# A change to a kernel

A Trainium2 kernel in Tile for eight cores. Each change is traced through the code before it is run; then its result is given, and at the end why.

## The inputs

From the reference program:

~~~python
D_MODEL = 1024
BATCH = 1
SEQ = 256
DEPTH = 2
HEAD_DIM = 64
MLA_HEADS = 4
MLA_Q_LORA = 256
MLA_KV_LORA = 128
MLA_NOPE = 64
MLA_ROPE = 32
MLA_V = 64
DIL_HEADS = 6
DIL_PATTERNS = ((128, 1), (512, 4), (2048, 16))
NSA_HEADS = 6
NSA_KV_GROUPS = 2
NSA_CMP_BLOCK = 32
NSA_CMP_STRIDE = 16
NSA_CMP_HIDDEN = 256
NSA_SEL_BLOCK = 64
NSA_TOP_N = 16
NSA_WINDOW = 512
Q_BLOCK = 128
MIX_WIDTH = (MLA_HEADS + DIL_HEADS + NSA_HEADS) * HEAD_DIM
D_FF = ((8 * D_MODEL // 3 + 255) // 256) * 256
ROPE_THETA = 10000.0
LN_EPS = 1e-5
RMS_EPS = 1e-6
NEG_INF = -1e30
FORCE_SCORE = 1e4
IN_SPLITS = (
    MLA_Q_LORA, MLA_KV_LORA, MLA_ROPE,
    DIL_HEADS * HEAD_DIM, DIL_HEADS * HEAD_DIM, DIL_HEADS * HEAD_DIM,
    NSA_HEADS * HEAD_DIM,
) + (NSA_KV_GROUPS * HEAD_DIM,) * 6 + (NSA_HEADS * 3,)
IN_WIDTH = sum(IN_SPLITS)
kernel_name = 'hybrid_mla_dilated_nsa_macaron_deepnorm'
_drawn_inputs = setup_float32
def setup_float32(seed: int = 0) -> dict:
    key = jax.random.key(0)
    k = jax.random.split(key, 14)
    beta = (8 * DEPTH) ** -0.25
    def nrm(kk, shape, scale):
        return jax.random.normal(kk, shape, jnp.float32) * scale
    return {
        'x': nrm(k[0], (BATCH, SEQ, D_MODEL), 1.0),
        'ffn_w_in': nrm(k[1], (DEPTH, 2, D_MODEL, 2 * D_FF), D_MODEL ** -0.5),
        'ffn_w_out': nrm(k[2], (DEPTH, 2, D_FF, D_MODEL), beta * D_FF ** -0.5),
        'ln_gain': 1.0 + nrm(k[3], (DEPTH, 3, D_MODEL), 0.02),
        'ln_bias': nrm(k[4], (DEPTH, 3, D_MODEL), 0.02),
        'w_in': nrm(k[5], (DEPTH, D_MODEL, IN_WIDTH), D_MODEL ** -0.5),
        'w_out': nrm(k[6], (DEPTH, MIX_WIDTH, D_MODEL), beta * MIX_WIDTH ** -0.5),
        'mla_q_norm': 1.0 + nrm(k[7], (DEPTH, MLA_Q_LORA), 0.02),
        'mla_kv_norm': 1.0 + nrm(k[8], (DEPTH, MLA_KV_LORA), 0.02),
        'mla_w_uq': nrm(k[9], (DEPTH, MLA_Q_LORA, MLA_HEADS * (MLA_NOPE + MLA_ROPE)), MLA_Q_LORA ** -0.5),
        'mla_w_ukv': nrm(k[10], (DEPTH, MLA_KV_LORA, MLA_HEADS * (MLA_NOPE + MLA_V)), MLA_KV_LORA ** -0.5),
        'nsa_cmp_pos': nrm(k[11], (DEPTH, 2, NSA_CMP_BLOCK, HEAD_DIM), 0.1),
        'nsa_cmp_w1': nrm(k[12], (DEPTH, 2, NSA_CMP_BLOCK * HEAD_DIM, NSA_CMP_HIDDEN),
                          (NSA_CMP_BLOCK * HEAD_DIM) ** -0.5),
        'nsa_cmp_w2': nrm(k[13], (DEPTH, 2, NSA_CMP_HIDDEN, HEAD_DIM), NSA_CMP_HIDDEN ** -0.5),
    }
def setup_float32(seed=0):
    import zlib
    import numpy as np
    out = dict(_drawn_inputs(seed))
    spreads = {}
    factors = {'mla_q_norm': 8.0, 'mla_kv_norm': 8.0, 'nsa_cmp_pos': 7.023}
    for name, (base, spread) in spreads.items():
        noise = np.random.default_rng([zlib.crc32(name.encode()), seed]).standard_normal(out[name].shape)
        drawn = base * np.exp(spread * noise) if base else spread * noise
        out[name] = __import__('jax').numpy.asarray(drawn.astype(out[name].dtype))
    for name, factor in factors.items():
        out[name] = (out[name] * factor).astype(out[name].dtype)
    return out
def setup_inputs():
    return {k: jnp.asarray(v).astype(jnp.bfloat16) for k, v in setup_float32(0).items()}
~~~

## The kernel

This version passes the check below. Parts that the changes do not touch are left out, as marked.

~~~python
import numpy as np
import ml_dtypes
import concourse.bass as bass
from concourse import mybir
BF = mybir.dt.bfloat16
F32 = mybir.dt.float32
H = mybir.dt.float16
ACT = mybir.ActivationFunctionType
OP = mybir.AluOpType
AX = mybir.AxisListType
ENG = mybir.EngineType
NC = 8
S = 256
D = 1024
T = 32
U = 16
HID = 352
MT = ((0, 128), (128, 128), (256, 96))
NEG = -1e30
ALPHA = 4.0 ** 0.25
GROUPS = [list(range(NC))]
SET_LN = "natural_log_exp_and_others"
SET_TANH = "exp_and_others"
def input_shard_spec():
    return {
        "ffn_w_out": (None, None, ("core_a", "core_b", "hbm"), None),
        "nsa_cmp_w1": (None, "hbm", None, ("core_a", "core_b")),
        "nsa_cmp_pos": (None, "hbm", None, None),
    }
def _const_tables():
    r64 = np.zeros((128, 128), np.float32)
    r32 = np.zeros((128, 128), np.float32)
    for m in range(128):
        d = m % 64
        if d < 32:
            r64[m + 32, m] = -1.0
        else:
            r64[m - 32, m] = 1.0
        d = m % 32
        if d < 16:
            r32[m + 16, m] = -1.0
        else:
            r32[m - 16, m] = 1.0
    sel = np.zeros((128, 128), np.float32)
# ... lines 45 to 88 left out
def kernel(tc, ins, outs):
    with (
        tc.sbuf_pool(name="wts", bufs=1) as wp,
        tc.sbuf_pool(name="fw", bufs=2) as fwp,
        tc.sbuf_pool(name="act", bufs=2) as ap_,
        tc.sbuf_pool(name="one", bufs=1) as one,
        tc.sbuf_pool(name="pk", bufs=3) as pk,
        tc.psum_pool(name="ps", bufs=7) as pp,
        tc.psum_pool(name="pw", bufs=1) as pw,
        tc.manual_schedule(),
    ):
        _body(tc, ins, outs, wp, fwp, ap_, one, pk, pp, pw)
def _body(tc, ins, outs, wp, fwp, ap_, one, pk, pp, pw):
# ... lines 102 to 112 left out
    def after(later, earlier):
        tc.add_manual_dep(
            later.ins,
            earlier.ins.name,
            mybir.DependencyInfo(mybir.DependencyClass.Sync, mybir.DependencyReason.DATA),
            reason="bulk load behind an exchange",
        )
    def ps(dt=F32, w=512):
        return pp.tile([128, w], dt, name="ps", tag="ps")
    nc.scalar.preload_act_table_set(SET_TANH)
    ident_t = wp.tile([128, 128], BF, name="ident")
    dma(out=ident_t[:], in_=ident_d[:, :])
    ident = ident_t[:]
    xn = wp.tile([128, 2, D], BF, name="xn")
    dma(out=xn[:], in_=x_d.rearrange("(a p) f -> p a f", p=128))
    def load_ffn(l, f, first=False):
        wi = fwp.tile([128, 8, 704], BF, name="wi")
        wo = fwp.tile([128, 3, D], BF, name="wo")
        src = ins["ffn_w_in"][l, f]
        insts = []
        n = 4 if first else 2
        q = 8 // n
        for h in range(n):
# ... lines 136 to 148 left out
    W = {}
    G = {}
    W[0, 0], _ = load_ffn(0, 0, True)
    xo_n = wp.tile([32, D], BF, name="xo_n")
    dma(out=xo_n[:], in_=x_d[bass.ds(pid * T, T), :])
    ftab = wp.tile([128, 4 * T + 16], F32, name="ftab")
    btab = wp.tile([128, 544], BF, name="btab")
    ct = wp.tile([128, 4, 128], BF, name="ct")
    rows = wp.tile([102, 128], BF, name="rows")
# ... lines 158 to 161 left out
    posr = wp.tile([32, 128], BF, name="posr")
# ... lines 163 to 171 left out
    def load_attn(l):
# ... lines 173 to 175 left out
        def ld(nm, c0, c1, n=2):
            t = wp.tile([128, 8, c1 - c0], BF, name=nm)
            q = 8 // n
            for h in range(n):
                insts.append(
                    dma(
                        out=t[:, q * h : q * h + q, :],
                        in_=wl[h * q * 128 : (h + 1) * q * 128, c0:c1].rearrange("(k p) f -> p k f", p=128),
                    )
                )
            a[nm] = t
        ld("wC", 1952, 2738, 4)
        ld("wB", 800, 1568, 4)
        ld("wD", 416, 800)
        ld("wE", 1568, 1952)
        ld("wA", 0, 416)
        a["w1"] = wp.tile([128, 16, 64], BF, name="w1")
        insts.append(dma(out=a["w1"][:], in_=ins["nsa_cmp_w1"][l, 0].rearrange("(j p) f -> p j f", p=128)))
        a["uk"] = wp.tile([128, 512], BF, name="uk")
        insts.append(dma(out=a["uk"][:], in_=ins["mla_w_ukv"][l]))
        a["uq"] = wp.tile([128, 2, 384], BF, name="uq")
        insts.append(dma(out=a["uq"][:], in_=ins["mla_w_uq"][l].rearrange("(k p) f -> p k f", p=128)))
        a["w2"] = wp.tile([64, 2, 4, 64], BF, name="w2")
        for v in range(2):
            insts.append(dma(out=a["w2"][:, v, :, :], in_=ins["nsa_cmp_w2"][l, v].rearrange("(q p) f -> p q f", p=64)))
        a["wo"] = wp.tile([128, 8, D], BF, name="awo")
# ... lines 202 to 211 left out
    eps_ln = wp.tile([128, 1], F32, name="eps_ln")
    eps_rms = wp.tile([128, 1], F32, name="eps_rms")
    nc.gpsimd.memset(eps_ln[:], 1e-5)
    nc.gpsimd.memset(eps_rms[:], 1e-6)
    ones = wp.tile([128, 4, 128], BF, name="ones")
# ... lines 217 to 219 left out
    identh = wp.tile([128, 128], H, name="identh")
    nc.vector.tensor_copy(identh[:], ident)
    qident = wp.tile([128, 128], BF, name="qident")
    nc.vector.tensor_scalar(qident[:], ident, 0.25, None, op0=OP.mult)
    xT = [ap_.tile([128, 8, 8, U], H, name=f"xT{h}") for h in range(2)]
    def x_chunk(kq):
        p_ = ps(BF, 1024)
        for c in range(2):
            for a in range(2):
                nc.tensor.transpose(
                    p_[:, c * 256 + a * 128 : c * 256 + a * 128 + 128],
                    xn[:, a, (2 * kq + c) * 128 : (2 * kq + c + 1) * 128],
                    ident,
                )
        src = p_[:, 0:512].rearrange("p (c r h t) -> p h r c t", c=2, h=2, t=U)
        nc.vector.tensor_copy(xT[0][:, :, 2 * kq : 2 * kq + 2, :], src[:, 0])
        nc.scalar.copy(xT[1][:, :, 2 * kq : 2 * kq + 2, :], src[:, 1])
    warm_t = wp.tile([128, 512], BF, name="warm")
    nc.gpsimd.memset(warm_t[:], 0.0)
    w_ = pw.tile([128, 512], F32, name="warm_ps")
    def warm(n):
        for _ in range(n):
            mm(w_[:], lhsT=warm_t[:, 0:128], rhs=warm_t[:], start=True, stop=True, skip_group_check=True)
    warm(14)
    class Exchange:
        def __init__(self, *dsts):
            self.dsts = dsts
            self.guard = tc.collective(replica_groups=GROUPS, shared_outs=list(dsts), sems=len(dsts))
            self.inc = {}
        def __enter__(self):
            self.cc = self.guard.__enter__()
            return self
        def __exit__(self, *exc):
            return self.guard.__exit__(*exc)
        def send(self, i, src, pattern="R p f -> S p R f", kind="repeat"):
            self.inc[i] = self.cc.remote_dma_broadcast_einops(
                self.dsts[i], src, remote_sem=self.cc.sems[i], **{kind: pattern}
            )
        def wait(self, i):
            self.cc.wait_inc(self.cc.sems[i], self.inc[i], acquire=[self.dsts[i]])
    def ffn(W_, xT, xo, l, j, mode, first=None, mid=None):
# ... lines 261 to 264 left out
        def f1(h, m, ks):
            if (h, m) not in f:
                if first:
                    b = f[1 - h, m][0] if (1 - h, m) in f else ps()
                    f[h, m] = (b, 256 * h)
                else:
                    f[h, m] = (ps(), 0)
            b, o = f[h, m]
# ... lines 273 to 283 left out
        def silu(h, m):
            n = MT[m][1]
            b, o = f[h, m]
            g, u = b[:n, o : o + 128], b[:n, o + 128 : o + 256]
            th = ap_.tile([128, 128], F32, name="th")
            nc.scalar.activation(th[:n, :], g, ACT.Tanh, scale=0.5)
            sg = ap_.tile([128, 128], F32, name="sg")
            nc.vector.scalar_tensor_tensor(sg[:n, :], th[:n, :], 1.0, g, op0=OP.add, op1=OP.mult)
            hid[h, m] = ap_.tile([128, 128], H, name=f"h{h}{m}")
            ev = nc.vector.tensor_tensor(hid[h, m][:n, :], sg[:n, :], u, op=OP.mult)
            if (h, m) == (0, 2):
                hid["ev"] = ev
# ... lines 296 to 310 left out
        def f2_send(h):
            snd = ap_.tile([128, 8, 8, U], H, name=f"snd{h}")
            for i in range(2):
                src = y[h][i][:].rearrange("p (c r t) -> p r c t", c=4, t=U)
                dst = snd[:, :, 4 * i : 4 * i + 4, :]
                ev = (nc.scalar.copy if i else nc.vector.tensor_copy)(dst, src)
            ex.send(h, snd[:].rearrange("p r c t -> p r (c t)"), "R p S f -> S p R f", "rearrange")
            fev.append(ev)
        def summed(r):
            z = ps()
            for i in range(8):
                mm(z[:, 0:128], lhsT=qident[:], rhs=r[:, i, :], start=(i == 0), stop=(i == 7))
            return z[:, 0:128].rearrange("p (c t) -> p c t", t=U)
        if mode == "attn":
            xhl = ap_.tile([128, 8, 2, T], H, name="xhl")
            xb, xl = xhl[:, :, 0, :], xhl[:, :, 1, :]
            hv = lambda t, h: t[:, :, h * U : (h + 1) * U]
        else:
            xb = ap_.tile([128, 2, 8, U], H, name="xb")
            xl = None
            hv = lambda t, h: t[:, h]
        rcv = [ap_.tile([128, 8, 8 * U], H, name=f"rcv{h}") for h in range(2)]
        views = [t[:] for t in rcv]
        if mode == "gather":
            dst = [ap_.tile([128, 8, 8, U], H, name=f"xT{h}") for h in range(2)]
            views += [t[:].rearrange("p r c t -> p r (c t)") for t in dst]
        elif mode == "out":
            dst = [wp.tile([128, 8, D], BF, name=f"oa{h}", tag="awo" if h else "wC") for h in range(2)]
            views += [t[:U] for t in dst]
        new = None if first else ap_.tile([128, 2, 8, U], F32, name="xo")
        with Exchange(*views) as ex:
            def send_x(h):
                if mode == "gather":
                    ex.send(2 + h, xb[:, h].rearrange("p c t -> p (c t)"))
                elif mode == "out":
                    ex.send(2 + h, finish_out(xb, h)[:])
            gens = [
                ln_stages(
                    (lambda h=h: summed(rcv[h])), xo, new, hv(xb, h), h, l, j, hv(xl, h) if xl is not None else None
                )
                for h in range(2)
            ]
            if first:
# ... lines 354 to 373 left out
                ex.wait(1)
                warm(2)
                z = ps()
                for h in range(2):
                    for i in range(8):
                        mm(z[:, h * 128 : h * 128 + 128], lhsT=qident[:], rhs=rcv[h][:, i, :], start=(i == 0), stop=(i == 7))
                v = lambda t: t.rearrange("p c (h t) -> p h c t", h=2)
                gen = ln_full(z, xo_box[0], v(xb), l, j, v(xl))
                next(gen)
                warm(5)
                next(gen)
                new = next(gen)
            else:
                for m in range(3):
                    f1(0, m, range(8))
# ... lines 389 to 403 left out
                next(gens[0])
                warm(2)
                next(gens[0])
                warm(1)
                next(gens[1])
                warm(2)
                next(gens[0])
                if mode == "gather":
                    send_x(0)
                next(gens[1])
                if mode != "out":
                    warm(3 if mode == "gather" else 6)
                    if mode == "attn":
                        next(gens[0])
                else:
                    send_x(0)
                next(gens[1])
# ... lines 421 to 430 left out
        if mode == "out":
            for h in range(2):
                dma(out=out[0].rearrange("(r h t) f -> h t r f", h=2, t=U)[h], in_=dst[h][:U])
            return
        return new, xhl if mode == "attn" else None, dst if mode == "gather" else None, [hid["ev"]] + fev
    lnev = []
    def ln_full(z, xo, xb, l, j, want_lo=None):
        def hct(ap):
            return ap.rearrange("p (h c t) -> p h c t", h=2, t=U)
        zf = ap_.tile([128, 256], F32, name="zf")
        zz = ap_.tile([128, 4, 8, U], BF, name="zz")
# ... lines 442 to 457 left out
        def bc(ap):
            return ap.rearrange("p (h t) -> p h t", t=U).unsqueeze(2).broadcast_to([128, 2, 8, U])
        msq = ap_.tile([128, T], F32, name="msq")
        var = ap_.tile([128, T], F32, name="var")
        rstd = ap_.tile([128, T], F32, name="rstd")
        xc = ap_.tile([128, 2, 8, U], F32, name="xc")
# ... lines 464 to 473 left out
        nc.vector.tensor_tensor(xc[:], xc[:], bc(rstd[:]), op=OP.mult)
        lnev.append(nc.vector.tensor_tensor(xb, xc[:], bb, op=OP.add))
        yield
        xo_n = ap_.tile([128, 2, 8, U], F32, name="xo")
        nc.vector.tensor_tensor(xo_n[:], xc[:], bb, op=OP.add)
        if want_lo is not None:
            nc.vector.tensor_tensor(want_lo, xo_n[:], xb, op=OP.subtract)
        yield xo_n
    def ln_stages(z, xo, xo_n, xb, h, l, j, want_lo=None):
        zf = ap_.tile([128, 8, U], F32, name=f"zf{h}")
        zz = ap_.tile([128, 8, 2, U], BF, name=f"zz{h}")
# ... lines 485 to 497 left out
        msq = ap_.tile([128, U], F32, name=f"msq{h}")
        var = ap_.tile([128, U], F32, name=f"var{h}")
        rstd = ap_.tile([128, U], F32, name=f"rstd{h}")
        nc.scalar.activation(msq[:], st[:, 0:U], ACT.Square)
        xc = ap_.tile([128, 8, U], F32, name=f"xc{h}")
# ... lines 503 to 506 left out
        nc.scalar.activation(rstd[:], var[:], ACT.Exp, scale=-0.5)
        i = (l * 3 + j) * 8
        gb = gains[:, i : i + 8].unsqueeze(2).broadcast_to([128, 8, U])
        bb = gains[:, 48 + i : 56 + i].unsqueeze(2).broadcast_to([128, 8, U])
        nc.vector.tensor_tensor(xc[:], xc[:], gb, op=OP.mult)
        yield
        nc.vector.tensor_tensor(xc[:], xc[:], rstd[:].unsqueeze(1).broadcast_to([128, 8, U]), op=OP.mult)
        lnev.append(nc.vector.tensor_tensor(xb, xc[:], bb, op=OP.add))
        yield
        nc.vector.tensor_tensor(xo_n[:, h], xc[:], bb, op=OP.add)
        if want_lo is not None:
            nc.vector.tensor_tensor(want_lo, xo_n[:, h], xb, op=OP.subtract)
        yield
    def ln_mid(z, xo, l, j):
        xb = ap_.tile([128, 2, 8, U], H, name="xb")
        dst = [ap_.tile([128, 8, 8, U], H, name=f"xT{h}") for h in range(2)]
        with Exchange(*[t[:].rearrange("p r c t -> p r (c t)") for t in dst]) as ex:
            gen = ln_full(z, xo, xb[:], l, j)
            next(gen)
            next(gen)
            for h in range(2):
                ex.send(h, xb[:, h].rearrange("p c t -> p (c t)"))
            nc.scalar.preload_act_table_set(SET_TANH)
            warm(12)
            xo = next(gen)
            ex.wait(0)
            ex.wait(1)
        return xo, dst
    def finish_out(xb, h):
        on = wp.tile([U, D], BF, name=f"on{h}", tag="wE" if h else "wD")
        for q in range(2):
            op_ = ps(H, 1024)
            for c in range(4):
                nc.tensor.transpose(op_[:U, c * 128 : (c + 1) * 128], xb[:, h, 4 * q + c, :], identh[:])
            (nc.scalar.copy if q else nc.vector.tensor_copy)(on[:, 512 * q : 512 * q + 512], op_[:U, 0:512])
        return on
    def proj(dst, wt, c0, x_, n=128):
        for k in range(8):
            mm(dst, lhsT=wt[:, k, c0 : c0 + n], rhs=x_[:, k, :], start=(k == 0), stop=(k == 7), skip_group_check=True)
    def proj2(dst, wt, c0, x_, n=128):
        for k in range(8):
            mm(
                dst.rearrange("p (a t) -> p a t", t=T),
                lhsT=wt[:, k, c0 : c0 + n],
                rhs=x_[:, k],
                start=(k == 0),
                stop=(k == 7),
                skip_group_check=True,
            )
    def attention(l, a, xhl, evs):
        wA, wB, wC, wD, wE = (a[n] for n in ("wA", "wB", "wC", "wD", "wE"))
        def sl(b, i, n=1):
            return b[:, i * T : (i + n) * T]
        def s2(ap):
            return ap
        TB = one.tile([128, 8, T], H, name="TB")
        KB = one.tile([128, 5, 8, T], H, name="KB")
        VB = one.tile([128, 5, 8, T], H, name="VB")
        LB = one.tile([128, 4, 8, T], H, name="LB")
        CB = one.tile([64, 8, 32], H, name="CB")
        with Exchange(TB[:], KB[:], VB[:], LB[:], CB[:]) as ex:
            return attention_body(l, a, xhl, evs, wA, wB, wC, wD, wE, sl, s2, TB, KB, VB, LB, CB, ex)
    def attention_body(l, a, xhl, evs, wA, wB, wC, wD, wE, sl, s2, TB, KB, VB, LB, CB, ex):
        cst = {}
        xb = xhl[:, :, 0, :]
        kb_ = ps()
        proj(s2(sl(kb_, 3)), wC, 256, xb)
        proj(s2(sl(kb_, 4)), wC, 512, xb)
        for i in range(3):
            proj(s2(sl(kb_, i)), wB, i * 128, xb)
        n = 5 * T
        kbs = pk.tile([128, 7 * T], H, name="kbs")
        nc.scalar.copy(kbs[:, :n], kb_[:, :n])
        t1 = pk.tile([128, 7 * T], F32, name="t1")
        t2 = pk.tile([128, 7 * T], F32, name="t2")
        nc.vector.tensor_tensor(t1[:, :n], kb_[:, :n], cosT[:, T : 6 * T], op=OP.mult)
        b0 = ps()
        proj(s2(sl(b0, 0)), wC, 0, xb)
        proj(s2(sl(b0, 1)), wC, 128, xb)
        rp = ps()
        mm(rp[:, :n], lhsT=r64, rhs=kbs[:, :n], start=True, stop=True, skip_group_check=True)
        g0 = one.tile([128, 8, T], H, name="g0")
        nc.scalar.copy(
            g0[:].rearrange("p (q v) t -> p v q t", v=2),
            b0[:, 0 : 2 * T].rearrange("p (v t) -> p v t", v=2).unsqueeze(2).broadcast_to([128, 2, 4, T]),
        )
        g1 = one.tile([128, 5 * T], H, name="g1")
        nc.vector.tensor_tensor(t2[:, :n], rp[:, :n], sinT[:, T : 6 * T], op=OP.mult)
        evs.append(nc.vector.tensor_tensor(g1[:], t1[:, :n], t2[:, :n], op=OP.add))
        ex.send(1, g1[:].rearrange("p (c t) -> p c t", t=T), "R p c t -> S p c R t")
        ex.send(0, g0[:], "R p S f -> S p R f", "rearrange")
        sq = pk.tile([128, 3 * T], H, name="sq")
        kph = pk.tile([32, 3, T], H, name="kph")
        rs = pk.tile([128, 2 * T], F32, name="rs")
        g2 = one.tile([128, 4 * T], H, name="g2")
        u1 = pk.tile([128, T], F32, name="u1")
        u2 = pk.tile([128, T], F32, name="u2")
        cn = pk.tile([128, 3, T], F32, name="cn")
        def lat_kr():
            lat = cst["lat"] = ps()
            proj2(lat[:, 0 : 2 * T], wA, 256, xhl)
            kr = cst["kr"] = ps()
            proj2(kr[0:32, 0 : 2 * T], wA, 384, xhl, 32)
        def lat_kr_c():
            lat, kr = cst["lat"], cst["kr"]
            nc.scalar.copy(cn[:, 0, :], lat[:, T : 2 * T])
            nc.vector.tensor_copy(kph[:, 0:2, :], kr[0:32, 0 : 2 * T].rearrange("p (a t) -> p a t", t=T))
            nc.vector.tensor_tensor(cn[:, 0, :], lat[:, 0:T], cn[:, 0, :], op=OP.add)
            nc.vector.tensor_tensor(kph[:, 2, :], kr[0:32, 0:T], kph[:, 0, :], op=OP.subtract)
            nc.scalar.activation(sq[:, 0:T], cn[:, 0, :], ACT.Square)
        def lat_mid():
            lat, kr = cst["lat"], cst["kr"]
            mm(lat[:, 2 * T : 3 * T], lhsT=o128, rhs=sq[:, 0:T], start=True, stop=True, skip_group_check=True)
            for j, r_ in ((2, sel), (3, rr)):
                for i in range(3):
                    mm(
                        kr[:, j * T : (j + 1) * T],
                        lhsT=r_[0:32, :],
                        rhs=kph[:, i, :],
                        start=(i == 0),
                        stop=(i == 2),
                        skip_group_check=True,
                    )
        def lat_tail():
            lat, kr = cst["lat"], cst["kr"]
            nc.scalar.activation(rs[:, 0:T], lat[:, 2 * T : 3 * T], ACT.Ln, bias=eps_rms[:])
            nc.scalar.activation(rs[:, 0:T], rs[:, 0:T], ACT.Exp, scale=-0.5)
            nc.vector.tensor_tensor(u1[:], kr[:, 2 * T : 3 * T], cosT[:, 0:T], op=OP.mult)
            nc.vector.tensor_tensor(u2[:], kr[:, 3 * T : 4 * T], sinT[:, 0:T], op=OP.mult)
            nc.vector.scalar_tensor_tensor(
                cn[:, 0, :], cn[:, 0, :], gains[:, 100 + l : 101 + l], rs[:, 0:T], op0=OP.mult, op1=OP.mult
            )
            nc.vector.tensor_tensor(u1[:], u1[:], u2[:], op=OP.add)
            nc.vector.tensor_copy(g2[:, 0:T], cn[:, 0, :])
            nc.vector.tensor_copy(g2[:, 2 * T : 3 * T], u1[:])
            nc.vector.tensor_tensor(g2[:, T : 2 * T], cn[:, 0, :], g2[:, 0:T], op=OP.subtract)
            evs.append(nc.vector.tensor_tensor(g2[:, 3 * T : 4 * T], u1[:], g2[:, 2 * T : 3 * T], op=OP.subtract))
            ex.send(3, g2[:].rearrange("p (c t) -> p c t", t=T), "R p c t -> S p c R t")
        qb = ps()
        qraw = pk.tile([128, 7 * T], H, name="qraw")
        qr = pk.tile([128, 7 * T], H, name="qr")
        qt1 = pk.tile([128, 7 * T], F32, name="t1")
        qt2 = pk.tile([128, 7 * T], F32, name="t2")
        dil, nsa = slice(T, 4 * T), slice(4 * T, 7 * T)
        def rope_in(w, b):
            nc.scalar.copy(qraw[:, w], b[:, w])
            nc.vector.tensor_tensor(qt1[:, w], b[:, w], cosQ[:, w], op=OP.mult)
        def rope_out(w):
            qrp = ps()
            mm(qrp[:, w], lhsT=r64, rhs=qraw[:, w], start=True, stop=True, skip_group_check=True)
            nc.vector.tensor_tensor(qt2[:, w], qrp[:, w], sinQ[:, w], op=OP.mult)
            nc.vector.tensor_tensor(qr[:, w], qt1[:, w], qt2[:, w], op=OP.add)
        for i in range(3):
            proj(s2(sl(qb, 1 + i)), wD, i * 128, xb)
        rope_in(dil, qb)
        if l:
            lat_kr()
        b1 = ps()
        proj(s2(sl(b1, 3)), wC, 384, xb)
        proj(s2(sl(b1, 4)), wC, 640, xb)
        rope_out(dil)
        if l:
            lat_kr_c()
            proj(s2(sl(b1, 0)), wB, 384, xb)
            lat_mid()
        for i in range(1 if l else 0, 3):
            proj(s2(sl(b1, i)), wB, 384 + i * 128, xb)
        g3 = one.tile([128, 5 * T], H, name="g3")
        nc.scalar.copy(g3[:], b1[:, 0 : 5 * T])
        ex.send(2, g3[:].rearrange("p (c t) -> p c t", t=T), "R p c t -> S p c R t")
        def nq_proj():
            qb2 = cst["qb2"] = ps()
            for i in range(3):
                for k in range(8):
                    for g in range(2):
                        mm(
                            s2(qb2[64 * g : 64 * g + 64, (4 + i) * T : (5 + i) * T]),
                            lhsT=wE[:, k, g * 192 + i * 64 : g * 192 + i * 64 + 64],
                            rhs=xb[:, k, :],
                            start=(k == 0),
                            stop=(k == 7),
                            tile_position=(0, 64 * g),
                            skip_group_check=True,
                        )
        def nsa_in():
            rope_in(nsa, cst["qb2"])
        if l == 0:
            nq_proj()
            nsa_in()
            warm(2)
            rope_out(nsa)
        else:
            lat_tail()
            warm(1)
        ex.wait(1)
        def nsa_rope():
            rope_out(nsa)
        def gate_proj():
            gp = cst["gp"] = ps()
            for k in range(8):
                for j in range(3):
                    mm(
                        gp[32 * j : 32 * j + 32, 0:6].rearrange("p (g b) -> p g b", g=2),
                        lhsT=xb[:, k, :],
                        rhs=wC[:, k, 768:786].rearrange("p (g j b) -> p j g b", g=2, j=3)[:, j],
                        start=(k == 0),
                        stop=(k == 7),
                        tile_position=(0, 32 * j),
                        skip_group_check=True,
                    )
        def qlat_proj():
            latq = cst["latq"] = ps()
            proj2(latq[:, 0 : 2 * T], wA, 0, xhl)
            proj2(latq[:, 2 * T : 4 * T], wA, 128, xhl)
        def qlat_sq():
            latq = cst["latq"]
            lq = latq[:, 0 : 4 * T].rearrange("p (i a t) -> p i a t", i=2, t=T)
            nc.scalar.copy(cn[:, 1:3, :], lq[:, :, 1, :])
            nc.vector.tensor_tensor(cn[:, 1:3, :], lq[:, :, 0, :], cn[:, 1:3, :], op=OP.add)
            nc.scalar.activation(sq[:, T : 3 * T].rearrange("p (i t) -> p i t", t=T), cn[:, 1:3, :], ACT.Square)
        def qlat_mid():
            latq = cst["latq"]
            for i in range(2):
                mm(
                    latq[:, 4 * T : 5 * T],
                    lhsT=o256,
                    rhs=sq[:, (1 + i) * T : (2 + i) * T],
                    start=(i == 0),
                    stop=(i == 1),
                    skip_group_check=True,
                )
        def qlat_rs():
            latq = cst["latq"]
            nc.scalar.activation(rs[:, T : 2 * T], latq[:, 4 * T : 5 * T], ACT.Ln, bias=eps_rms[:])
            nc.scalar.activation(rs[:, T : 2 * T], rs[:, T : 2 * T], ACT.Exp, scale=-0.5)
        T2 = one.tile([128, 2, S], H, name="T2")
        def raw2():
            ex.wait(0)
            for g in range(2):
                tb = TB[64 * g : 64 * g + 64].rearrange("p r t -> p (r t)")
                nc.vector.tensor_copy(T2[0:64, g, :], tb)
                nc.gpsimd.tensor_copy(T2[64:128, g, 0 : S - 1], tb[:, 1:S])
        Vn = one.tile([128, 2, 5, 128], H, name="Vn")
        def vnat(h):
            tp = ps(H, 1024)
            for v in range(5):
                nc.tensor.transpose(
                    tp[:, v * 128 : (v + 1) * 128],
                    VB[:, v, 4 * h : 4 * h + 4, :].rearrange("p r t -> p (r t)"),
                    identh[:],
                )
            src = tp[:, 0:640].rearrange("p (v d) -> p v d", v=5)
            nc.scalar.copy(Vn[:, h, 0:3, :], src[:, 0:3])
            nc.vector.tensor_copy(Vn[:, h, 3:5, :], src[:, 3:5])
        def vnat0():
            ex.wait(2)
            vnat(0)
        def vnat1():
            vnat(1)
        def zero_o():
            cst["oT"] = ps()
            mm(
                cst["oT"][:, 0 : 8 * T],
                lhsT=zeros,
                rhs=KB[:, 0].rearrange("p r t -> p (r t)"),
                start=True,
                stop=False,
                skip_group_check=True,
            )
        cqh = pk.tile([128, 2, T], H, name="cqh")
        cql = pk.tile([128, 2, T], H, name="cql")
        gate = pk.tile([96, 6], F32, name="gate")
        kl = pk.tile([128, T], H, name="kl")
        qnh = pk.tile([128, 2, T], H, name="qnh")
        qnl = pk.tile([128, 2, T], H, name="qnl")
        qpl = pk.tile([128, T], H, name="qpl")
        uq = a["uq"]
        def q_latent():
            for i in range(2):
                nc.vector.scalar_tensor_tensor(
                    cn[:, 1 + i, :],
                    cn[:, 1 + i, :],
                    gains[:, 96 + 2 * l + i : 97 + 2 * l + i],
                    rs[:, T : 2 * T],
                    op0=OP.mult,
                    op1=OP.mult,
                )
            nc.vector.tensor_copy(cqh[:], cn[:, 1:3, :])
            nc.vector.tensor_tensor(cql[:], cn[:, 1:3, :], cqh[:], op=OP.subtract)
        def q_up():
            mq = cst["mq"] = ps()
            for k in range(2):
                for j, c_ in enumerate((cqh, cql)):
                    for h in range(4):
                        mm(
                            mq[32 * h : 32 * h + 32, 0:T],
                            lhsT=uq[:, k, h * 96 + 64 : h * 96 + 96],
                            rhs=c_[:, k, :],
                            start=(k + j == 0),
                            stop=(k + j == 2),
                            tile_position=(0, 32 * h),
                            skip_group_check=True,
                        )
            for i in range(2):
                for k in range(2):
                    for j, c_ in enumerate((cqh, cql)):
                        for e in range(2):
                            mm(
                                mq[64 * e : 64 * e + 64, (2 + i) * T : (3 + i) * T],
                                lhsT=uq[:, k, (2 * i + e) * 96 : (2 * i + e) * 96 + 64],
                                rhs=c_[:, k, :],
                                start=(k + j == 0),
                                stop=(k + j == 2),
                                tile_position=(0, 64 * e),
                                skip_group_check=True,
                            )
        def gate_exp():
            nc.vector.tensor_scalar(gate[:], cst["gp"][:96, 0:6], -1.0, 80.0, op0=OP.mult, op1=OP.min)
            nc.scalar.activation(gate[:], gate[:], ACT.Exp)
        def gates():
            nc.vector.tensor_scalar(gate[:], gate[:], 1.0, None, op0=OP.add)
            nc.vector.reciprocal(gate[:], gate[:])
        def q_copy():
            mq = cst["mq"]
            nc.scalar.copy(qraw[:, 0:T], mq[:, 0:T])
            nc.scalar.copy(qnh[:], mq[:, 2 * T : 4 * T].rearrange("p (i t) -> p i t", t=T))
        def q_rot():
            mq = cst["mq"]
            nc.vector.tensor_tensor(kl[:], mq[:, 0:T], qraw[:, 0:T], op=OP.subtract)
            nc.vector.tensor_tensor(
                qnl[:], mq[:, 2 * T : 4 * T].rearrange("p (i t) -> p i t", t=T), qnh[:], op=OP.subtract
            )
            nc.vector.tensor_tensor(qt1[:, 0:T], mq[:, 0:T], cosT[:, 0:T], op=OP.mult)
        def q_rot2():
            mq = cst["mq"]
            mm(mq[:, T : 2 * T], lhsT=r32, rhs=qraw[:, 0:T], start=True, stop=False, skip_group_check=True)
            mm(mq[:, T : 2 * T], lhsT=r32, rhs=kl[:], start=False, stop=True, skip_group_check=True)
        def q_tail():
            mq = cst["mq"]
            nc.vector.tensor_tensor(qt2[:, 0:T], mq[:, T : 2 * T], sinT[:, 0:T], op=OP.mult)
            nc.vector.tensor_tensor(qt1[:, 0:T], qt1[:, 0:T], qt2[:, 0:T], op=OP.add)
            nc.vector.tensor_copy(qr[:, 0:T], qt1[:, 0:T])
            nc.vector.tensor_tensor(qpl[:], qt1[:, 0:T], qr[:, 0:T], op=OP.subtract)
        hz = pk.tile([64, 30], F32, name="hz")
        ht = pk.tile([64, 30], F32, name="ht")
        hsl = pk.tile([64, 32], H, name="hsl")
        nc.gpsimd.memset(hsl[:], 0.0)
        def pos_bias():
            pb = ps()
            for j in range(16):
                mm(pb[0:64, 0:1], lhsT=a["w1"][:, j, :], rhs=posT[:, l, j : j + 1], start=(j == 0), stop=(j == 15))
            cst["posb"] = pk.tile([64, 1], F32, name="posb")
            nc.vector.tensor_copy(cst["posb"][:], pb[0:64, 0:1])
        def compress():
            cps = cst["cps"] = ps()
            for j in range(16):
                mm(
                    cps[0:64, 0:30].rearrange("p (g w) -> p g w", g=2),
                    lhsT=a["w1"][:, j, :],
                    rhs=T2[:, :, 2 * j : 2 * j + 16 * 14 + 1 : 16],
                    start=(j == 0),
                    stop=(j == 15),
                    skip_group_check=True,
                )
        def compress2():
            cps = cst["cps"]
            posb = cst["posb"]
            nc.vector.tensor_scalar(hz[:], cps[0:64, 0:30], posb[:], None, op0=OP.add)
            nc.vector.tensor_scalar(ht[:], hz[:], -1.0, 80.0, op0=OP.mult, op1=OP.min)
            nc.scalar.activation(ht[:], ht[:], ACT.Exp)
        def compress_tail():
            nc.vector.tensor_scalar(ht[:], ht[:], 1.0, None, op0=OP.add)
            nc.vector.reciprocal(ht[:], ht[:])
            evs.append(nc.vector.tensor_tensor(hsl[:, 0:30], ht[:], hz[:], op=OP.mult))
            ex.send(4, hsl[:])
        KNh = one.tile([128, 2, S], H, name="KNh")
        KNl = one.tile([128, 2, S], H, name="KNl")
        Vmh = one.tile([128, 2, S], H, name="Vmh")
# ... lines 885 to 901 left out
        def mla_kh():
            kp = cst["kp"]
            for i in range(2):
                nc.scalar.copy(KNh[:, i, :], kp[:, i * S : (i + 1) * S])
        def mla_kl():
            for i in range(2):
                nc.vector.tensor_tensor(KNl[:, i, :], cst["kp"][:, i * S : (i + 1) * S], KNh[:, i, :], op=OP.subtract)
# ... lines 909 to 921 left out
        def mla_vc():
            vp = cst["vp"]
            nc.scalar.copy(Vmh[:, 0, :], vp[:, 0:S])
            nc.vector.tensor_copy(Vmh[:, 1, :], vp[:, S : 2 * S])
        cst["kc"] = pk.tile([128, 32], H, name="kc")
# ... lines 927 to 951 left out
        def cmp_kv2():
# ... lines 953 to 962 left out
            vc = pk.tile([16, 2, 64], H, name="vc")
            nc.vector.tensor_copy(vc[:15], kcp[0:15, 64:192].rearrange("p (g d) -> p g d", g=2))
            cst["vc"] = vc
        def pv(oh, lhsT, rhs, start=False):
            mm(
                cst["oT"][64 * (oh % 2) : 64 * (oh % 2) + 64, (oh // 2) * T : (oh // 2 + 1) * T],
                lhsT=lhsT,
                rhs=rhs,
                start=False,
                stop=False,
                tile_position=(0, 64 * (oh % 2)),
                skip_group_check=True,
            )
        def v3(sp, r0, rn):
            return sp[r0 : r0 + rn, 0:S].rearrange("p (r t) -> p r t", t=T)
        def mask_mm(sp, rows_, m, kk, w=S):
            mm(sp[:rows_, 0:w], lhsT=sel[:kk, :rows_], rhs=m[:kk, :], start=True, stop=False, skip_group_check=True)
        def make(rows_, scores, gcol, vsrc):
            d = {}
            def s_():
                d["sp"] = ps()
                scores(d["sp"])
            def m_():
                d["mx"] = pk.tile([128, 1], F32, name="mx")
                nc.vector.tensor_reduce(d["mx"][:rows_, :], d["sp"][:rows_, 0:S], axis=AX.X, op=OP.max, negate=True)
            def x_():
                d["E"] = pk.tile([128, S], H, name="E")
                d["ll"] = pk.tile([128, 1], F32, name="ll")
                nc.scalar.activation(
                    d["E"][:rows_, :],
                    d["sp"][:rows_, 0:S],
                    ACT.Exp,
                    bias=d["mx"][:rows_, :],
                    accum_out=d["ll"][:rows_, :],
                )
            def r_():
                nc.vector.reciprocal(d["ll"][:rows_, :], d["ll"][:rows_, :])
            def g_():
                d["dg"] = pk.tile([128, 128], H, name="dg")
                if gcol is None:
                    nc.gpsimd.tensor_scalar(
                        d["dg"][:rows_, :rows_], identh[:rows_, :rows_], d["ll"][:rows_, :], None, op0=OP.mult
                    )
                else:
                    nc.gpsimd.tensor_scalar(
                        d["dg"][:rows_, :rows_],
# ... lines 1009 to 1014 left out
            def t_():
                d["tp"] = ps()
                for h in range(2):
                    mm(
                        d["tp"][:, h * 128 : h * 128 + rows_],
                        lhsT=d["E"][:rows_, h * 128 : (h + 1) * 128],
                        rhs=d["dg"][:rows_, :rows_],
                        start=True,
                        stop=True,
                        skip_group_check=True,
                    )
            def c_():
                d["PT"] = pk.tile([128, 2, 128], H, name="PT")
                nc.scalar.copy(d["PT"][:, :, :rows_], d["tp"][:, 0:256].rearrange("p (h r) -> p h r", h=2)[:, :, :rows_])
            def v_():
                for h in range(2):
                    for i, (vfn, oh) in enumerate(vsrc):
                        pv(oh, vfn(h), d["PT"][:, h, i * 32 : (i + 1) * 32])
            return dict(S=s_, M=m_, X=x_, R=r_, G=g_, T=t_, C=c_, V=v_)
        packs = []
        for h0, hn in ((0, 4), (4, 2)):
            def sc(sp, h0=h0, hn=hn):
                mask_mm(sp, 32 * hn, mdil, 128)
                for i in range(hn):
                    h = h0 + i
                    p0 = 64 * (h % 2)
                    s = 1 + h // 2
                    mm(
                        v3(sp, 32 * i, 32),
                        lhsT=qr[p0 : p0 + 64, s * T : (s + 1) * T],
                        rhs=KB[p0 : p0 + 64, s - 1],
                        start=False,
                        stop=(i == hn - 1),
                        tile_position=(p0, 32 * i),
                        skip_group_check=True,
                    )
            packs.append(
                make(
                    32 * hn,
                    sc,
                    None,
                    [
                        ((lambda a_, h=h0 + i: Vn[:, a_, h // 2, 64 * (h % 2) : 64 * (h % 2) + 64]), 4 + h0 + i)
                        for i in range(hn)
                    ],
                )
            )
        for br, ks, vs in ((1, 3, 3), (2, 4, 4)):
            for g in range(2):
                def sc(sp, g=g, ks=ks):
                    mask_mm(sp, 96, mcaus, 128)
                    mm(
                        v3(sp, 0, 96),
                        lhsT=qr[64 * g : 64 * g + 64, 4 * T : 7 * T],
                        rhs=KB[64 * g : 64 * g + 64, ks],
                        start=False,
                        stop=True,
                        skip_group_check=True,
                    )
                packs.append(
                    make(
                        96,
                        sc,
                        g * 3 + br,
                        [
                            ((lambda a_, g=g, v=vs: Vn[:, a_, v, 64 * g : 64 * g + 64]), 10 + 3 * g + j)
                            for j in range(3)
                        ],
                    )
                )
        def cmp_pack():
            d = {}
            def s_():
                d["sp"] = ps()
                mask_mm(d["sp"], 96, mcmp, 32, 32)
                mm(
                    d["sp"][0:96, 0:32],
                    lhsT=qraw[:, 4 * T : 7 * T],
                    rhs=cst["kc"][:],
                    start=False,
                    stop=True,
                    skip_group_check=True,
                )
            def m_():
                d["mx"] = pk.tile([96, 2], F32, name="cmx")
                d["E"] = pk.tile([96, 2, 15], F32, name="cE")
                spv = d["sp"][:96, 0:32].rearrange("p (g w) -> p g w", g=2)[:, :, 0:15]
                nc.vector.tensor_reduce(d["mx"][:], spv, axis=AX.X, op=OP.max)
                nc.vector.tensor_tensor(
                    d["E"][:], spv, d["mx"][:].unsqueeze(2).broadcast_to([96, 2, 15]), op=OP.subtract
                )
            def x_():
                nc.scalar.activation(d["E"][:], d["E"][:], ACT.Exp)
            def r_():
                ll = pk.tile([96, 2], F32, name="cll")
                nc.vector.tensor_tensor(
                    d["E"][:], d["E"][:], cmp01[:96].unsqueeze(1).broadcast_to([96, 2, 15]), op=OP.mult
                )
                nc.vector.tensor_reduce(ll[:], d["E"][:], axis=AX.X, op=OP.add)
                nc.vector.tensor_scalar(ll[:], ll[:], 1e-30, None, op0=OP.max)
                nc.vector.reciprocal(ll[:], ll[:])
                d["ll"] = ll
            def g_():
                ll = d["ll"]
                nc.vector.tensor_tensor(ll[:], ll[:], gate[:, 0:6:3], op=OP.mult)
                d["P"] = pk.tile([96, 2, 16], H, name="cP")
                nc.vector.tensor_tensor(
                    d["P"][:, :, 0:15], d["E"][:], ll[:].unsqueeze(2).broadcast_to([96, 2, 15]), op=OP.mult
                )
            def t_():
                d["tp"] = ps(H, 1024)
                for g in range(2):
                    nc.tensor.transpose(d["tp"][0:15, g * 96 : g * 96 + 96], d["P"][:, g, 0:15], identh[:96, :96])
            def c_():
                d["PT"] = pk.tile([16, 192], H, name="cPT")
                nc.vector.tensor_copy(d["PT"][:15, :], d["tp"][0:15, 0:192])
            def v_():
                for g in range(2):
                    for j in range(3):
                        pv(10 + 3 * g + j, cst["vc"][:15, g, :], d["PT"][:15, g * 96 + j * 32 : g * 96 + j * 32 + 32])
            return dict(S=s_, M=m_, X=x_, R=r_, G=g_, T=t_, C=c_, V=v_)
        packs.append(cmp_pack())
        def sc(sp):
            mask_mm(sp, 128, mcaus, 128)
            for q_, k_ in ((qnh, KNh), (qnl, KNh), (qnh, KNl)):
                for h in range(4):
                    p0 = 64 * (h % 2)
                    mm(
                        sp[32 * h : 32 * h + 32, 0:S],
                        lhsT=q_[p0 : p0 + 64, h // 2, :],
                        rhs=k_[p0 : p0 + 64, h // 2, :],
                        start=False,
                        stop=False,
                        tile_position=(p0, 32 * h),
                        skip_group_check=True,
                    )
            for n, (q_, ks) in enumerate(((qr, 2), (qpl, 2), (qr, 3))):
                for h in range(4):
                    mm(
                        v3(sp, 32 * h, 32),
                        lhsT=q_[32 * h : 32 * h + 32, 0:T],
                        rhs=LB[32 * h : 32 * h + 32, ks],
                        start=False,
                        stop=(n == 2 and h == 3),
                        tile_position=(32 * h, 32 * h),
                        skip_group_check=True,
                    )
        packs.append(make(128, sc, None, [((lambda a_, h=h: Vmh[:, a_, h * 64 : (h + 1) * 64]), h) for h in range(4)]))
        if l == 0:
            hooks = {
                0: (gate_proj,),
                1: (gate_exp, raw2),
                2: (gates, lat_kr),
                3: (lat_kr_c, lat_mid, qlat_proj),
                4: (lat_tail, qlat_sq, qlat_mid, vnat0, pos_bias),
                5: (qlat_rs, q_latent, compress, vnat1, zero_o),
                6: (compress2, q_up),
                7: (compress_tail, q_copy, mla_k, q_rot),
                8: (mla_kh, q_rot2, mla_kl, q_tail, mla_v),
                9: (mla_vc,),
                10: (cmp_kv, cmp_kv2),
            }
            order = (0, 1, 2, 3, 4, 5, None, None, None, 7, None, 6)
        else:
            hooks = {
                0: (nq_proj, nsa_in, gate_proj),
                1: (nsa_rope, gate_exp, raw2, qlat_proj, pos_bias),
                2: (qlat_sq, gates, compress, qlat_mid),
                3: (qlat_rs, q_latent, compress2, vnat0, mla_k),
                4: (mla_kh, compress_tail, q_up, mla_kl, vnat1),
                5: (q_copy, zero_o, q_rot),
                6: (q_rot2, q_tail, mla_v, cmp_kv),
                7: (mla_vc, cmp_kv2),
            }
            order = (0, 1, 2, 3, 4, 5, None, 7, 6)
        packs = [None if i is None else packs[i] for i in order]
        n = len(packs)
        ob = one.tile([128, 8, T], H, name="ob")
        def wout(k0, k1):
            (nc.vector.tensor_copy)(ob[:, k0:k1, :], cst["oT"][:, k0 * T : k1 * T].rearrange("p (k t) -> p k t", t=T))
        def wmm(ks, first, last):
            if first:
                cst["yp"] = ps()
            yp = cst["yp"]
            for k in ks:
                for c in range(8):
                    mm(
                        yp[:, 0:256].rearrange("p (h c t) -> p c h t", h=2, t=U)[:, c],
                        lhsT=a["wo"][:, k, c * 128 : (c + 1) * 128],
                        rhs=ob[:, k, :],
                        start=(first and k == ks[0] and c == 0),
                        stop=(last and k == ks[-1]),
                        skip_group_check=True,
                    )
        for s in range(n + 6):
            def at(i, st_):
                if 0 <= i < n and packs[i]:
                    packs[i][st_]()
            at(s, "S")
            at(s - 6, "V")
            at(s - 3, "R")
            at(s - 3, "G")
            at(s - 1, "M")
            at(s - 4, "T")
            if s <= n:
                warm(1)
            at(s - 2, "X")
            at(s - 5, "C")
            for f_ in hooks.get(s, ()):
                f_()
            if s - 6 == n - 2:
                wout(0, 5)
                wmm((0, 1, 2, 3, 4), True, False)
        wout(5, 8)
        wmm((5, 6, 7), False, True)
        return cst["yp"]
    gains = wp.tile([128, 102], F32, name="gains")
    posT = wp.tile([128, 2, 16], BF, name="posT")
    cosT = wp.tile([128, 6 * T], F32, name="cosT")
    sinT = wp.tile([128, 6 * T], F32, name="sinT")
    cosQ = wp.tile([128, 7 * T], F32, name="cosQ")
    sinQ = wp.tile([128, 7 * T], F32, name="sinQ")
    def setup():
        p_ = ps(BF, 1024)
        nc.tensor.transpose(p_[:, 0:102], rows[:], ident[:102, :102])
        nc.tensor.transpose(p_[:, 128:160], posr[:], ident[:32, :32])
        nc.vector.tensor_copy(gains[:], p_[:, 0:102])
        nc.vector.tensor_scalar(gains[:, 96:100], gains[:, 96:100], 96.0 ** -0.5, None, op0=OP.mult)
        nc.vector.tensor_copy(posT[:], p_[:, 128:160].rearrange("p (l j) -> p l j", l=2))
        for dst, dq, off in ((cosT, cosQ, 0), (sinT, sinQ, 2 * T)):
            nc.gpsimd.tensor_copy(dst[:, 0:T], ftab[:, off : off + T])
            src = ftab[:, off + T : off + 2 * T].unsqueeze(1)
            nc.gpsimd.tensor_copy(
                dst[:, T : 6 * T].rearrange("p (s t) -> p s t", t=T), src.broadcast_to([128, 5, T])
            )
            nc.gpsimd.tensor_scalar(
                dq[:, T : 7 * T].rearrange("p (s t) -> p s t", t=T), src.broadcast_to([128, 6, T]), 0.125, None, op0=OP.mult
            )
    xo_box = []
    def own_x():
        p_ = ps(BF, 1024)
        for c in range(8):
            nc.tensor.transpose(p_[:, c * T : (c + 1) * T], xo_n[:, c * 128 : (c + 1) * 128], ident[:T, :T])
        t = ap_.tile([128, 2, 8, U], F32, name="xo")
        nc.vector.tensor_copy(t[:], p_[:, 0 : 8 * T].rearrange("p (c h t) -> p h c t", h=2, t=U))
        xo_box.append(t)
    a0 = G["a0"]
    def mid():
        own_x()
        setup()
    xo, xhl, _, ev = ffn(W[0, 0], xT, None, 0, 0, "attn", x_chunk, mid)
    after(a0[4], ev[0])
    after(a0[6], ev[2])
    W[1, 0], f10 = load_ffn(1, 0)
    evs = []
    zfn = attention(0, A0, xhl, evs)
    after(a0[12], evs[0])
    after(a0[19], evs[1])
    after(a0[21], evs[2])
    A1, a1 = load_attn(1)
    xo, xT = ln_mid(zfn, xo, 0, 1)
    after(a1[0], lnev[-1])
    n0 = len(lnev)
    xo, _, xT, ev = ffn(W[0, 1], xT, xo, 0, 2, "gather")
    after(a1[4], ev[1])
    after(a1[6], ev[2])
    after(a1[8], lnev[n0 + 1])
    W[1, 1], f11 = load_ffn(1, 1)
    xo, xhl, _, ev = ffn(W[1, 0], xT, xo, 1, 0, "attn")
    after(a1[13], ev[1])
    after(a1[14], ev[2])
    evs = []
    zfn = attention(1, A1, xhl, evs)
    after(a1[19], evs[1])
    after(a1[21], evs[2])
    xo, xT = ln_mid(zfn, xo, 1, 1)
    ffn(W[1, 1], xT, xo, 1, 2, "out")
~~~

## The check

Each version is built for the chip and then run in the instruction-level simulator with its race detector on. The run must end, and the outputs must be finite and agree with the reference within bounds. A version can fail by a data race, a semaphore race, a deadlock, NaN or inf, wrong values, a read of memory that it has not written, or a refusal by the build. The simulator fills memory that was never written with NaN and refuses most reads of bytes that still belong to an earlier tile. Tile gives a tile its slot at its first write; tiles of one tag take their slots in the order in which the code first writes them, while other ready work may be reordered; a deadlock over slots is found when the kernel is built. The race detector takes semaphore waits and drains, with what follows from them, as order. Queue order serves between TensorE's matmuls and transposes, except in the row-tile case below; on another engine it does not order a compute instruction's write after an earlier compute instruction's read, whatever the distance. It also counts as data races, when nothing orders them, two engines on one PSUM bank and 32-partition quadrant, reads included; two matmuls from different row tiles of one tiling mode into one bank and quadrant; and two Pool instructions in which different Q7 cores both read or both write the same 16 partitions, the cores being counted from each operand's start partition. A wait on an engine's compute instruction covers its earlier compute instructions. Most reads of SBUF or PSUM bytes last written under another tensor's name are refused, padding included.

## Change 1, to the kernel above

~~~diff
--- before.py
+++ after.py
@@ -664,13 +664,13 @@
         b1 = ps()
         proj(s2(sl(b1, 3)), wC, 384, xb)
         proj(s2(sl(b1, 4)), wC, 640, xb)
-        rope_out(dil)
         if l:
             lat_kr_c()
-            proj(s2(sl(b1, 0)), wB, 384, xb)
+        rope_out(dil)
+        for i in range(3):
+            proj(s2(sl(b1, i)), wB, 384 + i * 128, xb)
+        if l:
             lat_mid()
-        for i in range(1 if l else 0, 3):
-            proj(s2(sl(b1, i)), wB, 384 + i * 128, xb)
         g3 = one.tile([128, 5 * T], H, name="g3")
         nc.scalar.copy(g3[:], b1[:, 0 : 5 * T])
         ex.send(2, g3[:].rearrange("p (c t) -> p c t", t=T), "R p c t -> S p c R t")
@@ -1187,6 +1187,7 @@
                 7: (mla_vc, cmp_kv2),
             }
             order = (0, 1, 2, 3, 4, 5, None, 7, 6)
+        wm = {} if l == 0 else {}
         packs = [None if i is None else packs[i] for i in order]
         n = len(packs)
         ob = one.tile([128, 8, T], H, name="ob")
@@ -1216,8 +1217,7 @@
             at(s - 3, "G")
             at(s - 1, "M")
             at(s - 4, "T")
-            if s <= n:
-                warm(1)
+            warm(wm.get(s, 0))
             at(s - 2, "X")
             at(s - 5, "C")
             for f_ in hooks.get(s, ()):
~~~

### Trace

1. Hunks in order.
 - Hunk 1, `attention_body`: for l = 1, `lat_kr_c()` moves ahead of `rope_out(dil)`, the three wB projections into `b1` become adjacent, and `lat_mid()` moves behind them. It touches ps banks `lat`, `kr`, `b1`, `qrp`, and SBUF `cn`, `kph`, `sq`, `qt2`, `qr`.
 - Hunk 2: a new Python dict `wm`, empty on both branches. No buffer.
 - Hunk 3: `if s <= n: warm(1)` becomes `warm(wm.get(s, 0))`. It touches the `warm_ps` bank and TensorE's queue.

2. Hunk 1 at l = 0. Old: `rope_out(dil)`, then `range(0, 3)` projections. New: `if l` skipped, `rope_out(dil)`, `range(3)`, `if l` skipped. The emitted sequence is identical, so layer 0 is unaffected here.

3. Hunk 1 at l = 1, operands. `lat_kr()` still runs directly after `rope_in(dil, qb)` and sets `cst["lat"]` and `cst["kr"]`. The b1 groups 3 and 4 follow, then `lat_kr_c`. Its reads are `lat[:, T : 2 * T]` and `kr[0:32, 0 : 2 * T]`, that is columns 32..63 and 0..63, written by `proj2(lat[:, 0 : 2 * T], ...)` and `proj2(kr[0:32, 0 : 2 * T], ...)`. Every byte has a writer before its first read.

4. PSUM slots: does the order of first writes under tag "ps" change? Old: qb, lat, kr, b1, qrp. New: lat and kr in `lat_kr`, b1 at `proj(s2(sl(b1, 3)), ...)`, then qrp inside `rope_out`; `lat_kr_c` and `lat_mid` call no `ps()`. The order is the same. In this section kb_, b0, rp, qb, lat, kr, b1 make seven, so qrp is an eighth. kb_'s last readers are `nc.scalar.copy(kbs...)` and the t1 multiply, both queued far earlier, so qrp needs nothing from the moved code. No slot cycle arises.

5. Could in-order queues wait on each other at l = 1?
 - VectorE: qt1, kph copy, cn add, kph subtract, qt2, qr.
 - ScalarE: qraw copy, cn copy, Square, g3 copy.
 - TensorE: lat and kr, b1 groups 3 and 4, qrp, b1 groups 0, 1, 2, `lat_mid`.
 The cn add waits for the ScalarE cn copy, which waits for `lat`. The qt2 multiply waits for qrp, which waits only for qraw. `lat_mid` waits for Square and the kph subtract, neither of which waits for a later TensorE instruction. The g3 copy waits for b1 group 2. Every edge points backward in code order, so the graph is acyclic.

6. Banks and accumulation. `lat_mid` writes `lat[:, 2 * T : 3 * T]` and `kr[:, j * T : (j + 1) * T]` in banks that ScalarE and VectorE have read. The Trainium skill's PSUM page says two engines on one bank and quadrant collide, whatever the columns. Those reads end in the cn add and the kph subtract. Square follows the cn add and feeds the first `lat_mid` matmul; the kph subtract feeds the kr matmuls through `kph[:, 2, :]`. Tile also tracks same-bank pairs within a tensor.
 For b1, the starts clear bits across the bank, but each eight-matmul group completes before the next opens: 3, 4, 0, 1, 2. Earlier columns keep their data. Column i still takes wB at 384 + 128i, so g3 keeps its layout.

7. Other tiles: are any tag orders disturbed? `cn`, `kph` and `sq` now get first writes before `qt2` (tag "t2") and `qr`. These tags differ, so no tag's internal sequence moves. `evs` still receives g1, the g2 tail, then hsl, so `after(a1[19], evs[1])` names the same producer. `ex.send(2, ...)` stays ahead of `lat_tail`'s `ex.send(3, ...)`.

8. Hunk 3 trips. At s = 0, a middle s = 6 and the last s = n + 5, `wm.get(s, 0)` gives 0 and `for _ in range(n)` inside `warm` emits nothing. Layer 0 has n = 12, layer 1 has n = 9; the loop bound `n + 6` and the test `s - 6 == n - 2` still see `n`.
 Did a removed matmul carry needed data or order? It wrote only `w_[:]`, from `warm_t`, and no printed line reads `w_`. Between `at(s - 4, "T")` and `at(s - 2, "X")`, X reads scores from its own S matmuls, so that dependency stands alone. `warm(14)` and later calls still write the bank on TensorE alone. What goes is clock warmth, a matter of time.

9. Left-out parts: lines of make, mla_k, mla_v and cmp_kv are not printed; neither hunk edits them, and they follow the moved section.

10. Weighing: no fault was found. The riskiest new access is the early `lat_kr_c` read of `lat` and `kr`, closed by the preceding `lat_kr()` call and Tile's tracked dependency; next is the deferred `lat_mid`, closed by its inputs `sq` and `kph`. The forecast is a pass with unchanged values.

Verdict before the run: it passes the check (chance of passing: 95 in 100).

### Result

The version passed the check.

## Why change 1 passed

A near version read memory that it had not written, or went out of bounds:

~~~text
concourse.bass_interp.WorkerFailure: Worker process crashed during simulation: 1 (exit code 1), 2 (exit code 1), 4 (exit code 1), 6 (exit code 1)
Worker 1 raised RuntimeError: Attempt to read data for sbuf tensor qr_635 (id: 93) accessed memory that's uninitialized
(The other workers' errors are in this exception's `raised`, and on stderr.)
~~~

From that version to this one:

~~~diff
--- before.py
+++ after.py
@@ -667,4 +667,5 @@
         if l:
             lat_kr_c()
+        rope_out(dil)
         for i in range(3):
             proj(s2(sl(b1, i)), wB, 384 + i * 128, xb)
~~~

The change takes `rope_out(dil)` out of its place before `if l:` and puts it back after `lat_kr_c()`; it must run somewhere before the dilated packs. That call is the only printed writer of columns T to 4T (32 to 127) of `qr`: inside it, `nc.vector.tensor_tensor(qr[:, w], qt1[:, w], qt2[:, w], op=OP.add)` with `dil = slice(T, 4 * T)`. The two dilated packs read exactly those columns through `lhsT=qr[p0 : p0 + 64, s * T : (s + 1) * T]`, with s from 1 to 3. `rope_out(nsa)` writes 4T to 7T and `q_tail` writes 0 to T, so neither stands in.

The near version differs by that one added line. Without it, its run stopped with "Attempt to read data for sbuf tensor qr_635 ... uninitialized". The message names the tensor, not the reader; the reader is likely the first dilated score matmul. The rule comes from the check: a version can fail by a read of memory that it has not written.

In this version the call stands outside both `if l:` blocks, so both layers write the columns before the packs read them. The rest of the change only reorders independent work or drops warm matmuls: `lat_mid` still follows `lat_kr_c`, `g3` still copies all five `b1` groups, and the removed warm matmuls wrote a bank that no printed line reads.

On a chip. No chip run of this version is shown, and a pass in the simulator leaves that open.

The trace in hindsight. The forecast was right. Step 2, with the order in step 5, decided it: `rope_out(dil)` is still issued in both layers. No step named the readers of `qr` columns 32 to 127, and step 10 put the risk at `lat_kr_c` instead.

Step 3 is false in "Its reads are `lat[:, T : 2 * T]` and ...": the cn add also reads `lat[:, 0:T]`, columns 0 to 31, which `proj2` likewise writes. Step 5 is false in "qrp waits only for qraw": by step 4 it is the eighth tile over seven slots, so it needs a released slot too.

In step 6 the `kph[:, 2, :]` edge covers only i = 2, not the earlier i = 0 and i = 1 matmuls; Tile's same-bank tracking covers those. The pass settles the slot and bank doubts for the simulator.

To carry over. When a change moves a helper call across layer branches, list the columns it alone writes and confirm the call still runs on every branch before their first reader.
